# A change to a kernel

A Trainium2 kernel in raw Bass. Each change is traced through the code before it is run; then its result is given, and at the end why.

## The inputs

From the reference program:

~~~python
D_MODEL = 1024
BATCH = 1
SEQ = 512
DEPTH = 2
N_MIXERS = 2
HEAD_DIM = 128
N_MAIN_HEADS = 12
N_MEM_HEADS = 4
N_MEM = 256
INNER = (N_MAIN_HEADS + N_MEM_HEADS) * HEAD_DIM
MAIN_W = N_MAIN_HEADS * HEAD_DIM
MEM_W = N_MEM_HEADS * HEAD_DIM
RET_KEY_DIM = HEAD_DIM // 2
BLOCK_Q = 128
RET_CHUNK = 128
ROPE_BASE = 10000.0
EPS = 1e-6
NEG = -1e30
FOX_IN = 3 * MAIN_W + N_MAIN_HEADS + MEM_W + INNER
RET_IN = 2 * N_MAIN_HEADS * RET_KEY_DIM + MAIN_W + MEM_W + INNER
N_FOX = len(range(0, DEPTH, N_MIXERS))
N_RET = len(range(1, DEPTH, N_MIXERS))
DEPTH_2 = 1
GRID_W = 64
CTX_LEN = 256
D_HYENA = 512
D_GLA = D_MODEL - D_HYENA
GLA_HEADS = 4
GLA_DK = D_GLA // 2
GLA_DV = D_GLA
GLA_HEAD_DK = GLA_DK // GLA_HEADS
GLA_HEAD_DV = GLA_DV // GLA_HEADS
GATE_RANK = 16
GATE_NORMALIZER = 16.0
GLA_CHUNK = 64
SHORT_CONV = 3
FILTER_EMB = 33
FILTER_BANDS = (FILTER_EMB - 1) // 2
FILTER_HIDDEN = 64
FAST_DECAY_PCT = 0.3
SLOW_DECAY_PCT = 1.5
DECAY_TARGET = 1e-2
D_FF = 4 * D_MODEL
def setup_inputs(seed=0):
    out = dict(first_inputs(seed))
    for name, value in second_inputs(seed + 1).items():
        if name != "x":
            out[name + "_2"] = value
    return out
def setup_inputs(seed=0):
    import zlib
    import numpy as np
    out = dict(_drawn_inputs(seed))
    spreads = {}
    factors = {'mem_norm_g': 8.0,
     'ctx_2': 3.322,
     'c_ctx_2': 4.573,
     'conv_b_2': 4.389,
     'gk_w_fwd_2': 3.048,
     'gk_b_fwd_2': 8.0,
     'gk_w_bwd_2': 4.036,
     'gk_b_bwd_2': 8.0,
     'gla_norm_2': 8.0,
     'norm_mlp_2': 3.795}
    for name, (base, spread) in spreads.items():
        noise = np.random.default_rng([zlib.crc32(name.encode()), seed]).standard_normal(out[name].shape)
        drawn = base * np.exp(spread * noise) if base else spread * noise
        out[name] = __import__('jax').numpy.asarray(drawn.astype(out[name].dtype))
    for name, factor in factors.items():
        out[name] = (out[name] * factor).astype(out[name].dtype)
    return out
~~~

## The kernel

This version passes the check below. Parts that the changes do not touch are left out, as marked.

~~~python
import math
from contextlib import ExitStack
import numpy as np
import concourse.bass as bass
from concourse import mybir
ALU = mybir.AluOpType
ACT = mybir.ActivationFunctionType
AX = mybir.AxisListType
F32 = mybir.dt.float32
F32R = mybir.dt.float32r
BF16 = mybir.dt.bfloat16
U32 = mybir.dt.uint32
KB = 1024
BASE = 16640
NRAW, NW = 5, 3
T = 512
MAGIC = 12582912.0
TWO_PI_HI = 6.28125
# ... lines 19 to 24 stand in the diff
for _n, _w in (("g0", 8), ("g1", 8), ("gm", 8), ("gf", 8), ("gmix", 8), ("gmlp", 8), ("gfin", 8),
               ("bada", 48), ("cw", 36), ("cb", 12), ("hb", 4), ("gn", 1), ("bf", 1), ("c", 8),
               ("cc", 8), ("fr", 1), ("fb", 3), ("nt", 4)):
    PAR[_n] = (_at, _w)
    _at += _w
NPAR = _at
OUT2 = tuple((n, kh) for kh in range(2) for n in range(4))
FF = [("up", 0), ("up", 1)]
# ... lines 33 to 118 left out
    def also(self, *name):
        self.marks.at[name] = self, self.n
    def last(self):
        return self, self.n
class Engine:
    def __init__(self, eng):
        self.eng, self.seen = eng, {}
    def wait_ge(self, *marks):
        for m in marks:
            if m and self.seen.get(m[0], 0) < m[1]:
                self.seen[m[0]] = m[1]
                self.eng.wait_ge(m[0].sem, m[1])
class Tally:
    def wait_ge(self, *a):
        pass
    def then_inc(self, *a):
        pass
# ... lines 136 to 189 left out
def build(nc, a, out, stack):
    done = Marks()
# ... lines 192 to 198 left out
    by_pe, by_dve, by_act, by_pool = (signal(n) for n in ("tensor_done", "vector_done", "scalar_done", "gpsimd_done"))
# ... lines 200 to 209 left out
    bank = [psum[:, i, :] for i in range(8)]
# ... lines 211 to 221 left out
    onesr = at("ones", [128, 128], 164.5, F32R)
    ones = onesr[:, :].bitcast(F32)
    mask = at("mask", [128, 128], 165)
    par = at("par", [128, NPAR], 165.5)
    o1 = 165.5 * KB + 4 * ((NPAR + 7) // 8 * 8)
    small = {}
    for n, w in (("eps", 8), ("sc", 8), ("scc", 8), ("mod", 48), ("modc", 16), ("gx", 8), ("gxc", 8), ("gx2", 8), ("gfx", 8),
                 ("mx", 8), ("nmx", 8), ("sum", 8), ("rs", 8), ("cq", 48), ("tq", 16)):
        small[n] = at(n, [128, w], 0, F32, int(o1))
# ... lines 231 to 237 stand in the diff
    cq = small["cq"][:, :].rearrange("p (i h) -> p i h", i=4)
    ada_acc = [at("ada%d" % i, [128, 1024], o) for i, o in enumerate((140, 144, 201.5, 104))]
    C0 = 167.5
    T1, T2 = at("T1", [128, T], C0 + 30), at("T2", [128, T], C0 + 32)
    R = at("R", [128, T], C0 + 38)
    ACC = at("ACC", [128, T], C0 + 24)
    ACC2 = at("ACC2", [128, T], C0 + 22)
# ... lines 245 to 291 left out
    R2 = at("R2", [128, T], C0 + 20)
# ... lines 293 to 311 left out
    RH = [R, at("RH", [128, T], 84)]
# ... lines 313 to 350 left out
    EM_TURN = {("ends", 0, 0): 1, ("ends", 0, 1): 0, ("decays", 0, 0): 1, ("decays", 0, 1): 0,
               ("decays", 1, 0): 1, ("decays", 1, 1): 2, ("ends", 1, 0): 3, ("ends", 1, 1): 0}
    turns = {}
    def temp(*name):
        return (T1, T2)[turns[name] % 2]
    def temp_free(*name):
        return done("temp", turns[name] - 2) if turns[name] > 2 else None
    def tensor(pe):
        free = {i: () for i in range(8)}
        def mm(dst, w, x, start, stop):
            return pe.eng.matmul(dst, w, x, start=start, stop=stop, skip_group_check=True)
        def turn(dst, x):
            return pe.eng.transpose(dst, x, ident[:, :])
        def fold(acc, g, n, h):
            b = 6 + h
            pe.wait_ge(done("ada", g, n), *free[b])
            for j in range(4):
                i = turn(bank[b][:, 128 * j:128 * j + 128], ada_acc[acc][:, 512 * h + 128 * j:512 * h + 128 * j + 128])
# ... lines 369 to 374 left out
        def features(tag, xh, xl, kts, first, last, banks, u, hi=nothing, lo=nothing, by_k=False, hooks=None, kh=0, keep=False):
# ... lines 376 to 469 left out
        def scales(tag, acc, n):
            pe.wait_ge(done("squared", tag), done("ones"), *free[6])
            mm(bank[6][:, 0:n], ones[:, :], acc[:, 0:n], True, True).then_inc(*by_pe("sum", tag))
            free[6] = (done("sum kept", tag),)
            pe.wait_ge(*free[7])
            for t in range(n // 128):
                i = mm(bank[7][:, t:t + 1], acc[:, 128 * t:128 * t + 128], ones[:, 0:1], t == 0, t == n // 128 - 1)
# ... lines 477 to 511 left out
        def mem_turn(l, h):
            pe.wait_ge(done("m probs", l, h))
            for j in range(2):
                b = (4, 7)[j]
                pe.wait_ge(*free[b])
                for i in range(4):
                    e = turn(bank[b][:, 128 * i:128 * i + 128], S4[:, i, 128 * j:128 * j + 128])
                e.then_inc(*by_pe("m turned", l, h, j))
                free[b] = (done("m pt", l, h, j),)
        def mem_attend(l, h):
# ... lines 522 to 526 left out
            free[5] = (done("z used", l, 12 + h),)
# ... lines 528 to 535 left out
        mem_keys(0, 0, 2, lambda: scales("x0", ACC, T))
        mem_keys(0, 1, 3)
        scales("mem", ACC2, 256)
# ... lines 539 to 558 left out
        for i in range(4):
            e = turn(bank[6][:, 128 * i:128 * i + 128], CT[:, 128 * i:128 * i + 128])
        e.then_inc(*by_pe("gates turned"))
        free[6] = (done("cq"),)
# ... lines 563 to 578 left out
        def fox_turn(h):
            pe.wait_ge(done("f probs", h))
            for j in (0, 1, 3, 2):
                b, o = BK[j], 0 if j != 3 else 384
                pe.wait_ge(*free[b])
                for i in range(j, 4):
                    c = o + 128 * (i - j)
                    e = turn(bank[b][:, c:c + 128], Sc[:, OFF_S[i] + 128 * j:OFF_S[i] + 128 * j + 128])
# ... lines 587 to 589 left out
        def fox_attend(h):
# ... lines 591 to 604 left out
            free[5] = (done("z used", 0, h),)
# ... lines 606 to 635 left out
        unit_f(("qm", 2), (0, 1), *hi_lo("x1"), by_k=1, beside=lambda: scales("x1", ACC, T))
# ... lines 637 to 647 left out
        def ret_scores(p):
            def both(*at_once):
# ... lines 650 to 658 left out
            both((0, 0), (0, 1))
            both((1, 0), (1, 1))
            both((2, 0), (3, 1))
            free[PLACE[0][0]] = (done("r pt", 2 * p, 0),)
            free[PLACE[0][2]] = (done("r pt", 2 * p + 1, 0),)
            both((3, 0), (2, 1))
            for j, odd in ((1, 1), (3, 1), (1, 0), (3, 0), (2, 0), (2, 1)):
                free[PLACE[j][2 * odd]] = (done("r pt", 2 * p + odd, j),)
        def ret_attend(h):
# ... lines 668 to 681 left out
            free[b] = (done("z used", 1, h) if h < 11 else done("l", "o", 1, h),)
        def ret_sum(h):
            pe.wait_ge(done("r squared", h), done("ones"), *free[6])
# ... lines 685 to 711 left out
        def filter_norm():
            pe.wait_ge(done("energy", 3), *free[4])
            for c in range(4):
                i = mm(bank[4][:, c:c + 1], EN[:, 128 * c:128 * c + 128], ones[:, 0:1], c == 0, c == 3)
# ... lines 716 to 728 left out
        def phases(tag, x_cos, x_sin, ft, banks, which=range(4)):
# ... lines 730 to 733 left out
                for k in (k0, k0 + 1):
                    mm(bank[b], FTH[:, k, cs, c], xh[:, k, :], k == k0, False)
                    mm(bank[b], FTH[:, k, cs, c], xl[:, k, :], False, False)
                pe.wait_ge(done("dft low"))
                for k in (k0, k0 + 1):
                    i = mm(bank[b], FTL[:, k, cs, c], xh[:, k, :], False, k == k0 + 1)
                i.then_inc(*by_pe("spectrum", tag, ft, n))
# ... lines 741 to 752 stand in the diff
            for n in range(4):
                free[SP_BANKS[ft][n]] = (done("spectrum kept", ft, n),)
        pe.wait_ge(*free[4])
        for k in range(2):
            mm(bank[4][0:1, :], FTH[:, k, 1, 0:1], URH[:, k, :], k == 0, False)
            i = mm(bank[4][0:1, :], FTH[:, k, 1, 0:1], URL[:, k, :], False, k == 1)
        i.then_inc(*by_pe("even sum"))
        free[4] = (done("even sum kept"),)
        def turn_u(c):
            b = 2 + c
            pe.wait_ge(done("u", c), *free[b])
            for k in range(4):
                ut = UT[:, c, :].rearrange("p (n two) -> p two n", two=2)[:, k // 2, 128 * (k % 2):128 * (k % 2) + 128]
                i = turn(bank[b][:, 128 * k:128 * k + 128], ut)
# ... lines 767 to 771 left out
        unit_f(("hx1", 0), (2, 3), *hi_lo("x2"), by_k=2)
# ... lines 773 to 780 left out
        pe.wait_ge(done("squared", "ctx"), *free[4])
        mm(bank[4][:, 0:256], ones[:, :], ACC[:, 0:256], True, True).then_inc(*by_pe("sum", "ctx"))
        free[4] = (done("sum kept", "ctx"),)
# ... lines 784 to 807 left out
        def both_gates(d):
            for n, (b, src, t0) in enumerate(((2, GR, 0), (3, GR, 2), (7, GC, 0))):
                pe.wait_ge(done("bias row", n // 2), done("gk"), *free[b])
# ... lines 811 to 829 left out
        for j in range(2):
            b = 5 + j
            pe.wait_ge(done("kept", ("gk", 0), j), *free[b])
            for k in range(4):
                i = turn(bank[b][:, 128 * k:128 * k + 128], kT[:, j, 128 * k:128 * k + 128])
# ... lines 835 to 843 left out
        def gla_context(i):
            hc = slice(128 * i, 128 * i + 128)
            pe.wait_ge(done("lg", 1, 2), done("masks in"), *free[3])
            for d, seq in enumerate((((0, 4, 0), (0, None, 1), (1, 4, 1)), ((0, 5, 0), (1, 5, 1), (1, None, 0)))):
                for n, (t, mk, s) in enumerate(seq):
                    o = 256 * d + 128 * t
                    e = mm(bank[3][:, o:o + 128], MS[:, mk, :] if mk else ones[:, :], LC[:, d, s, hc], d == 0 and n == 0,
# ... lines 851 to 905 left out
        def gla_sum(i, banks):
            for h in range(2):
                k = 4 + 2 * i + h
                pe.wait_ge(done("g squared", i, h), *free[banks[h]])
# ... lines 910 to 937 left out
        def first_shift():
            pe.wait_ge(done("shift sums"), *free[7])
            for j in range(2):
                i = mm(bank[7][:, j:j + 1], WA[:, 128 * j:128 * j + 128], ones[:, 0:1], j == 0, j == 1)
# ... lines 942 to 956 left out
        def first_tiles():
            pe.wait_ge(done("squared", "x3"), *free[6])
            mm(bank[6], ones[:, :], ACC[:, :], True, False)
        def first_scale():
            pe.wait_ge(done("last square", "x3"))
            mm(bank[6], ones[:, :], temp("last", "x3")[:, :], False, True).then_inc(*by_pe("sum", "x3"))
            by_pe.also("temp", turns["last", "x3"])
# ... lines 964 to 1013 left out
        def turn_out(t, half):
            b = END_BANKS[half][t]
            pe.wait_ge(*free[b], *((done("sums read"),) if b == 6 else ()))
            for k in range(4 * half, 4 * half + 4):
                pe.wait_ge(done("weighted", k))
                i = turn(bank[b][:, 128 * (k % 4):128 * (k % 4) + 128], XG[:, k, 128 * t:128 * t + 128])
            i.then_inc(*by_pe("turned out", t, half))
        pe.wait_ge(*free[6])
        for src, mark, last in ((ACC, done("squared", "x5"), False), (temp("last", "x5"), None, True)):
            pe.wait_ge(mark)
            for t in range(4):
                if last:
                    pe.wait_ge(done("last square half", t // 2))
                i = mm(bank[6][:, t:t + 1], src[:, 128 * t:128 * t + 128], ones[:, 0:1], not last and t == 0, last and t == 3)
# ... lines 1028 to 1035 left out
    def vector(dve):
        eng = dve.eng
        tt, ts = eng.tensor_tensor, eng.tensor_scalar
        now = {"q read": None, "s read": None, "pt read": None, "nmx free": None, "z read": None, "v read": None}
        ada_last, ada_free, silu = {}, {}, []
        def stt(dst, x, s, y, op0, op1):
            return eng.scalar_tensor_tensor(out=dst, in0=x, scalar=s, in1=y, op0=op0, op1=op1)
        count = [0]
        def turn(*name):
            count[0] += 1
            turns[name] = count[0]
            return temp(*name)
        def temp_used(*name):
            by_dve.also("temp", turns[name])
# ... lines 1050 to 1070 left out
        def ada(i, g, k):
            for n, acc in enumerate(ada_targets(g)):
# ... lines 1073 to 1076 left out
                else:
                    dve.wait_ge(done("raw", i), ada_last[acc])
                    stt(ada_acc[acc][:, :], x, c[:, k:k + 1], ada_acc[acc][:, :], ALU.mult, ALU.add).then_inc(*by_dve())
# ... lines 1080 to 1093 left out
        def add_square(tag, k, n, first=False, last=False, acc=ACC, free=None):
            q = turn("square", tag, k)
# ... lines 1096 to 1103 left out
            if last:
                by_dve.also("squared", tag)
        def scaled_low(tag, k, src, g, xh, xl):
            dve.wait_ge(done("h", tag, k))
            stt(xl[:, k, :], src[:, k, :], g, xh[:, k, :].bitcast(F32), ALU.mult, ALU.subtract).then_inc(*by_dve("l", tag, k))
        def store_q(tag, j, scale, rx):
            dve.wait_ge(done("unit", tag, j), done("scale", rx), now["q read"])
            stt(Qt[:, j, :], bank[j], -QSCALE, scale[:, :], ALU.mult, ALU.mult).then_inc(*by_dve("q", tag, j))
            by_dve.also("kept", tag, j)
        def gate_in(tag, j, dst, scale, rx):
            t = turn("gate", tag, j)
# ... lines 1115 to 1117 left out
            stt(dst, t[:, :], 1.0, dst, ALU.add, ALU.mult).then_inc(*by_dve("gated", tag, j))
            temp_used("gate", tag, j)
        def gate_plain(tag, j, b, dst):
            t = turn("gate", tag, j)
            dve.wait_ge(done("tanh", tag, j), *wide)
            stt(dst, t[:, :], 1.0, bank[b], ALU.add, ALU.mult).then_inc(*by_dve("gated", tag, j))
# ... lines 1124 to 1146 left out
        def finish(l, tile, out, gate, gated, b):
            t = turn("out", l, tile)
            dve.wait_ge(out, gated)
            dve.wait_ge(temp_free("out", l, tile))
            stt(t[:, :], bank[b], 0.5, gate, ALU.mult, ALU.mult).then_inc(*by_dve("z used", l, tile))
            now["z read"] = by_dve.last()
            if low_by_dve(l, tile):
                dve.wait_ge(done("h", "o", l, tile), now["z read"])
                tt(OL[:, tile, :], t[:, :], OH[:, tile, :].bitcast(F32), ALU.subtract).then_inc(*by_dve("l", "o", l, tile))
                temp_used("out", l, tile)
        def mem_attend(l, h):
            now["pt read"] = done("m out", l, h)
            tag = ("zm", 2 * l + h // 2)
            finish(l, 12 + h, done("m out", l, h), Zt[:, h % 2, :], done("gated", tag, h % 2), 5)
        def mem_keep(l, j, b):
# ... lines 1162 to 1168 stand in the diff
        for k in range(8):
            scaled_low("x0", k, X, P("g0", k), HH, HL)
        dve.wait_ge(done("consts"))
        eng.tensor_copy(onesr[:, :], onesf[:, :]).then_inc(*by_dve("ones"))
        feed.split_next()
        feed.take()
        for k in range(8):
            add_square("x0", k, T, k == 0, k == 7)
# ... lines 1177 to 1180 left out
        for kh in range(2):
            feed.take()
            for k in range(4 * kh, 4 * kh + 4):
                add_square("mem", k, 256, k == 0, k == 7, ACC2)
        for j in range(2):
            store_q(("qm", 0), j, R, "x0")
        feed.unit()
        dve.wait_ge(done("unit", "forget", 0), done("scale", "x0"))
        tt(CT[:, :], bank[4], R[:, :], ALU.mult).then_inc(*by_dve("kept", "forget", 0))
# ... lines 1190 to 1202 left out
        for j in range(2):
            gate_in(("zm", 0), j, Zt[:, j, :], R, "x0")
# ... lines 1205 to 1210 left out
        eng.tensor_tensor_scan(CT[:, :], ones[:, 0:1].to_broadcast([128, T]), CB[:, :], 0.0, ALU.mult,
# ... lines 1212 to 1219 left out
        for j in range(2):
            store_q(("qm", 1), j, R, "x0")
# ... lines 1222 to 1229 left out
        for j in range(2):
            gate_in(("zm", 1), j, Zt[:, j, :], R, "x0")
# ... lines 1232 to 1238 left out
        def fox_begin(h):
            for i in (3, 2, 0, 1):
# ... lines 1241 to 1244 left out
                if i:
                    stt(s[:, 0:n - 128], bank[b][:, o:o + n - 128], cq[:, i, h:h + 1], CB[:, 0:n - 128], ALU.subtract,
                        ALU.subtract).then_inc(*by_dve())
                dve.wait_ge(done("masked", h))
                stt(s[:, n - 128:n], bank[b][:, o + n - 128:o + n], cq[:, i, h:h + 1], CM[:, n - 128:n], ALU.subtract,
# ... lines 1250 to 1276 left out
        for p in range(6):
            feed.take()
            for j in range(2):
                dve.wait_ge(done("unit", ("fk", p), j), now["q read"] if p else None)
                tt(Kt[:, j, :], bank[j], R[:, :], ALU.mult).then_inc(*by_dve("kept", ("fk", p), j))
# ... lines 1282 to 1288 left out
            for j in range(2):
                store_q(("fq", p), j, R, "x0")
# ... lines 1291 to 1296 left out
            for t in range(3):
# ... lines 1298 to 1300 left out
                stt(VL[:, t, :], bank[t // 2][:, 256 * (t % 2):256 * (t % 2) + 256], rcol[:, 2 + t:3 + t],
# ... lines 1302 to 1305 left out
            for j in range(2):
                gate_in(("fz", p), j, Zt[:, j, :], R, "x0")
# ... lines 1308 to 1312 left out
        def project_out(l, steps):
            tag = ("x1", "x2")[l]
# ... lines 1315 to 1321 left out
            def squares(t):
                add_square(tag, t, T, t == 0, t == 7, free=free)
                if l == 1:
                    add_square("x2 gf", t, T, t == 0, t == 7, ACC2)
# ... lines 1326 to 1367 left out
        def rotate(p):
            read = done("r scored", p - 1, 2, 1) if p else done("m scored", 1, 3, 3)
            t = turn("rotate q", p)
            dve.wait_ge(done("kept", ("rqk", p), 0), turned, temp_free("rotate q", p))
# ... lines 1372 to 1378 left out
            t = turn("rotate k", p)
            dve.wait_ge(temp_free("rotate k", p))
# ... lines 1381 to 1390 left out
        def values_low(p, t):
            dve.wait_ge(done("rv high", p, 2 * (t // 2) + 1), done("r out", 2 * p - 1) if p else done("m out", 1, 3))
            stt(RVL[:, t, :], bank[t // 2][:, 256 * (t % 2):256 * (t % 2) + 256], rcol[:, 2 + t:3 + t],
# ... lines 1394 to 1411 left out
        def ret_square(h):
            dve.wait_ge(done("r square", h))
            tt(OL[:, h, :], SQ[:, :], OH[:, h, :].bitcast(F32), ALU.subtract).then_inc(*by_dve("r squared", h))
        def ret_norm(h):
            gated = done("gated", ("rz", h // 2), h % 2)
            dve.wait_ge(done("r scale", h), gated)
            tt(R[:, :], R[:, :], Zt[:, h % 2, :], ALU.mult).then_inc(*by_dve())
            if h < 11:
                finish(1, h, by_dve.last(), R[:, :], None, (5, 7)[h % 2])
                return
            dve.wait_ge(by_dve.last())
            stt(bank[7], bank[7], 0.5, R[:, :], ALU.mult, ALU.mult).then_inc(*by_dve("z used", 1, h))
            dve.wait_ge(done("h", "o", 1, h), done("z used", 1, h))
# ... lines 1425 to 1444 left out
        def filter_layer(l):
# ... lines 1446 to 1451 left out
            for part in (TWO_PI_HI, TWO_PI_LO):
                dve.wait_ge(by_dve.last())
                stt(FH[:, :], FA[:, :], -part, FH[:, :], ALU.mult, ALU.add).then_inc(*by_dve())
# ... lines 1455 to 1489 left out
        steps = {(0, 0): [lambda: ret_norm(10), lambda: ret_square(11)], (0, 1): [lambda: ret_norm(11)], (3, 1): [filter_norm]}
        for i, at_step in enumerate(((0, 3), (1, 0), (1, 1))):
            steps[at_step] = [lambda i=i: filter_layer(i)]
        for i, at_step in enumerate(((2, 0), (2, 1), (2, 2), (3, 0))):
            steps[at_step] = [lambda i=i: filter_taps(i)]
        steps[(1, 3)] = [lows_of_taps]
        steps[(2, 1)].insert(0, lambda: taps_low(0))
        steps[(2, 2)].insert(0, lambda: taps_low(1))
# ... lines 1498 to 1503 stand in the diff
        m = by_dve.last()
        stt(gx2[:, :], mod[:, 32:40], 1.0, P("gmlp", 0, 8), ALU.add, ALU.mult).then_inc(*by_dve())
        dve.wait_ge(m)
        tt(gfx[:, :], gx[:, :], P("gf", 0, 8), ALU.mult).then_inc(*by_dve())
        stt(gxc[:, :], modc[:, 8:16], 1.0, P("gmix", 0, 8), ALU.add, ALU.mult).then_inc(*by_dve("gains"))
        def keep_spectrum(ft):
            for n in (1, 3):
                dve.wait_ge(done("spectrum", "filter", ft, n))
                eng.tensor_copy(KS[:, 4 * ft + n, :], bank[SP_BANKS[ft][n]]).then_inc(*by_dve("spectrum kept", ft, n))
        def normed(tag, src, gain, scale, n, bias, xh, xl):
            def low(k):
                t = temp("normed", tag, k)
                dve.wait_ge(done("h", tag, k), done("even sum") if tag == "x2" and k > 3 else None)
                stt(xl[:, k, 0:n], t[:, 0:n], bias[:, k:k + 1], xh[:, k, 0:n].bitcast(F32), ALU.add,
                    ALU.subtract).then_inc(*by_dve("l", tag, k))
                temp_used("normed", tag, k)
            for k in range(8):
                t = turn("normed", tag, k)
                dve.wait_ge(temp_free("normed", tag, k))
                stt(t[:, 0:n], src[:, k, 0:n], gain[:, k:k + 1], scale[:, 0:n], ALU.mult,
                    ALU.mult).then_inc(*by_dve("normed", tag, k))
                if k:
# ... lines 1526 to 1545 stand in the diff
        def conv(tag, j, b, c, dst):
            b3, d3 = (v.rearrange("p (r w) -> p r w", w=64) for v in (bank[b], dst))
            dve.wait_ge(done("conv", tag, j))
            stt(d3[:, :, 1:64], b3[:, :, 0:63], P("cw", c), d3[:, :, 1:64], ALU.mult, ALU.add).then_inc(*by_dve())
            dve.wait_ge(by_dve.last())
            stt(d3[:, :, 0:63], b3[:, :, 1:64], P("cw", 24 + c), d3[:, :, 0:63], ALU.mult, ALU.add).then_inc(*by_dve("kept", tag, j))
        def keep_u(c):
            s = slice(128 * c, 128 * c + 128)
# ... lines 1554 to 1556 left out
        for half in range(2):
# ... lines 1558 to 1566 left out
            for j in range(2):
                c = 2 * half + j
                t = turn("conv", c)
# ... lines 1570 to 1575 left out
        for k in range(8):
            add_square("ctx", k, 256, k == 0, k == 7, free=done("sum", "x2"))
# ... lines 1578 to 1633 left out
        dve.wait_ge(done("gains"), done("scale", "ctx"))
        normed("ctx", CX, gxc, R, 256, modc, CH, CL)
        feed.unit()
        def hyena_out(c):
            t = turn("hyena", c)
            dve.wait_ge(done("inverse kept", c))
            stt(t[:, :], UT[:, c, :], P("hb", c), t[:, :], ALU.mult, ALU.add).then_inc(*by_dve())
# ... lines 1641 to 1650 left out
        for n, x in enumerate((GR, GC)):
            dve.wait_ge(done("kept", ("latent", "latent ctx")[n], 0))
            eng.memset(x[64:65, :], 1.0).then_inc(*by_dve("bias row", n))
        for j in range(2):
            gate_plain(("og", 0), j, 2 + j, OG[:, j, :])
        def both_gates(d):
            tiles = [turn("decay", d, n) for n in range(2)] + [T3]
            for n, (b, dst) in enumerate(((2, LG[:, d, 0:2, :]), (3, LG[:, d, 2:4, :]), (7, LC[:, d, :, :]))):
                dve.wait_ge(done("decay log", d, n), *wide)
                stt(dst.rearrange("p t n -> p (t n)"), bank[b], 0.0, tiles[n][:, :], ALU.min,
# ... lines 1661 to 1665 left out
        eng.tensor_copy(kT[:, 1, :], bank[1]).then_inc(*by_dve("kept", ("gk", 0), 1))
# ... lines 1667 to 1688 left out
        def gla_step(i, n):
            for d in range(2):
                last = 64 * (n if d == 0 else 7 - n) + (63 if d == 0 else 0)
                dve.wait_ge(done("step", i, n, 1), done("state", i, d, n), done("ep", i, d))
                stt(SS[d][:, n + 1, :], SS[d][:, n, :], EP[i][d][:, last:last + 1], bank[6 + d][:, 0:256], ALU.mult,
# ... lines 1694 to 1702 left out
        def gla_square(i, h):
            k, t = 4 + 2 * i + h, turn("g square", i, h)
            dve.wait_ge(done("g square", i, h))
            tt(YL[:, k, :], t[:, :], YH[:, k, :].bitcast(F32), ALU.subtract).then_inc(*by_dve("g squared", i, h))
            temp_used("g square", i, h)
        def gla_norm(i, h, banks):
            head = 2 * i + h
            dve.wait_ge(done("g scale", i, h), done("gated", ("og", i), h))
            stt(RH[h][:, :], RH[h][:, :] if i else bank[banks[h]], P("gn"), OG[:, head, :], ALU.mult,
                ALU.mult).then_inc(*by_dve("g weight", i, h))
            t = turn("g out", i, h)
            dve.wait_ge(by_dve.last(), temp_free("g out", i, h))
            stt(t[:, :], bank[4 + h], 0.5, RH[h][:, :], ALU.mult, ALU.mult).then_inc(*by_dve("g out", i, h))
        def gla_low(i, h):
            k, t = 4 + 2 * i + h, temp("g out", i, h)
# ... lines 1718 to 1767 left out
        for k in range(8):
# ... lines 1769 to 1771 left out
            else:
                dve.wait_ge(by_dve.last())
                stt(WA[:, :], x, sh, WA[:, :], ALU.mult, ALU.add).then_inc(*by_dve())
        by_dve.also("shift sums")
        def out2_keep(n):
            for j in range(2):
                t, b = 2 * n + j, OUT_BANKS[n][j]
                dve.wait_ge(done("unit", ("out2", n), j), done("x2 scaled"))
                stt(X[:, t, :], bank[b], mod[:, 16 + t:17 + t], X[:, t, :], ALU.mult, ALU.add).then_inc(*by_dve("kept", ("out2", n), j))
                if t == 7:
                    turn("last", "x3")
# ... lines 1783 to 1798 left out
        def norm_half(ks, kh):
            def low(k):
                dve.wait_ge(done("h", "x4", k))
                stt(HL[:, k, :], bank[4 + k % 2], mod[:, 24 + k:25 + k], HH[:, k, :].bitcast(F32), ALU.add,
                    ALU.subtract).then_inc(*by_dve("l", "x4", k))
            for k in ks:
                dve.wait_ge(done("scale rows", "x3"), done("l", "x4", k - 2) if k > 1 else None, *(done("half", ("up", 0), kh, j) for j in range(2)))
                stt(bank[4 + k % 2], X[:, k, :], gx2[:, k:k + 1], bank[7], ALU.mult, ALU.mult).then_inc(*by_dve("x4", k))
# ... lines 1807 to 1810 left out
        for j in range(2):
            dve.wait_ge(done("unit", ("up", 0), j), done("scale", "x3"))
            tt(E[j][:, :], bank[j], R[:, :], ALU.mult).then_inc(*by_dve("kept", ("up", 0), j))
# ... lines 1814 to 1826 left out
        def x_sums(kh):
# ... lines 1828 to 1832 left out
            stt(XS[1][:, 0, :, :], b22, -1.0, b12, ALU.mult, ALU.subtract).then_inc(*by_dve())
# ... lines 1834 to 1842 left out
        def seven(u):
# ... lines 1844 to 1853 left out
            for j in (1, 0):
                k = 2 * (u % 2) + j
                t = turn("hidden", u // 2, k)[:, :].rearrange("p (a c) -> p a c", a=2)
                dve.wait_ge(done("relu", u // 2, k))
                stt(t, of_seven(j), 0.0, t, ALU.max, ALU.mult).then_inc(*by_dve("f", u // 2, k))
                by_dve.also("kept", ("up", u), j)
        def up(u):
# ... lines 1861 to 1867 left out
            for j in range(2):
                k = 2 * (u % 2) + j
                t = turn("hidden", g, k)
# ... lines 1871 to 1881 left out
        def down(g, n):
            for j in range(2):
# ... lines 1884 to 1887 left out
                if g == 7 and t == 7:
                    for h in range(2):
                        c = slice(256 * h, 256 * h + 256)
                        stt(X[:, t, c], bank[DOWN_BANKS[n % 2][j]][:, c], mod[:, 40 + t:41 + t], X[:, t, c], ALU.mult, ALU.add).then_inc(*by_dve("last tile", h))
                    by_dve.also("kept", ("down", g, n), j)
                    turn("last", "x5")
                    continue
                stt(X[:, t, :], bank[DOWN_BANKS[n % 2][j]], mod[:, 40 + t:41 + t], X[:, t, :], ALU.mult, ALU.add).then_inc(*by_dve("kept", ("down", g, n), j))
# ... lines 1896 to 1911 left out
    def scalar(act):
        eng = act.eng
        now = {"s read": None, "sm free": None, "pt read": None, "v read": None, "sq free": None, "tables": None}
        def fn(dst, src, f, **k):
            return eng.activation(dst, src, f, **k)
        def copy(dst, src):
            return eng.activation(dst, src, ACT.Copy)
        def tables(name):
            if now["tables"] != name:
                now["tables"] = name
                eng.preload_act_table_set(name)
# ... lines 1923 to 1939 left out
        def square(tag, k, src, n, *marks, scale=1.0):
            q = temp("square", tag, k)
            act.wait_ge(*marks, temp_free("square", tag, k))
            fn(q[:, 0:n], src, ACT.Square, scale=scale).then_inc(*by_act("square", tag, k))
        def last_square(tag, src, mark):
            q = temp("last", tag)
            act.wait_ge(mark, temp_free("last", tag))
            fn(q[:, :], src, ACT.Square).then_inc(*by_act("last square", tag))
        def scales(tag, n, dst, c, free=None):
            b = bank[6]
            tables(LOGS)
            act.wait_ge(done("sum", tag), done("eps"), free)
            fn(dst, b[:, 0:n], ACT.Ln, scale=1.0 / 1024, bias=eps[:, 0:1]).then_inc(*by_act("sum kept", tag))
# ... lines 1953 to 1955 left out
            fn(rc, bank[7][:, 0:n // 128], ACT.Ln, scale=1.0 / 1024, bias=eps[:, 0:1]).then_inc(*by_act("sum col kept", tag))
# ... lines 1957 to 1960 left out
        def rstd(mark, kept, made, b, n, dst, dim, *free):
            tables(LOGS)
            act.wait_ge(mark, done("eps"), *free)
            fn(dst, bank[b][:, 0:n], ACT.Ln, scale=1.0 / dim, bias=eps[:, 0:1]).then_inc(*by_act(*kept))
            act.wait_ge(by_act.last())
            fn(dst, dst, ACT.Exp, scale=-0.5).then_inc(*by_act(*made))
        def tanh_kept(tag, j, dst):
            t = temp("gate", tag, j)
            tables(TANHS)
            act.wait_ge(done("kept", tag, j), temp_free("gate", tag, j))
            fn(t[:, :], dst, ACT.Tanh, scale=0.5).then_inc(*by_act("tanh", tag, j))
        def tanh_bank(tag, j, b):
            t = temp("gate", tag, j)
            tables(TANHS)
            act.wait_ge(done("unit", tag, j), temp_free("gate", tag, j))
            fn(t[:, :], bank[b], ACT.Tanh, scale=0.5).then_inc(*by_act("tanh", tag, j))
        def mem_begin(l, h):
            act.wait_ge(done("m least", l, h), now["s read"], now["sm free"])
            for i in range(4):
                fn(S4[:, i, :], bank[2 + i // 2][:, 256 * (i % 2):256 * (i % 2) + 256], ACT.Exp, bias=nmx[:, i:i + 1],
# ... lines 1981 to 1986 left out
        def finish(l, tile):
            t = temp("out", l, tile)
            act.wait_ge(done("z used", l, tile))
# ... lines 1990 to 2012 left out
        scales("x0", T, R[:, :], 2)
# ... lines 2014 to 2016 left out
        fn(CB[:, :], CT[:, :], ACT.Abs, bias=P("bf")).then_inc(*by_act("gate abs"))
# ... lines 2018 to 2020 left out
        tables(TANHS)
# ... lines 2022 to 2024 left out
        tables(LOGS)
        act.wait_ge(m, done("eps"))
        fn(CB[:, :], CB[:, :], ACT.Ln, bias=one).then_inc(*by_act("gate log"))
# ... lines 2028 to 2050 left out
        def fox_begin(h):
            for i in (3, 2, 0, 1):
                s = Sc[:, OFF_S[i]:OFF_S[i] + 128 * (i + 1)]
                act.wait_ge(done("f least", h, i), now["sm free"])
                fn(s, s, ACT.Exp, bias=nmx[:, i:i + 1], scale=-1.0, accum_out=sm[:, i:i + 1]).then_inc(*by_act("f exp", h, i))
# ... lines 2056 to 2099 left out
        def project_out(l, steps):
            tag = ("x1", "x2")[l]
            def squares(n, j):
                t, m = 2 * n + j, done("kept", ("out", l, n), j)
                square(tag, t, X[:, t, :], T, m, now["pt read"])
                if l == 1:
                    square("x2 gf", t, X[:, t, :], T, m, scale=P("gf", t))
# ... lines 2107 to 2140 left out
        def ret_square(h):
# ... lines 2142 to 2145 left out
            now["sq free"] = done("r squared", h)
        def ret_rstd(h):
            rstd(done("r sum", h), ("r sum kept", h), ("r scale", h), 6, T, R[:, :], 128,
                 *((done("z used", 1, h - 1),) if h else (done("f out", 11), done("gated", ("fz", 5), 1))))
# ... lines 2150 to 2192 left out
        def filter_layer(l):
            act.wait_ge(done("phase", l))
            now["tables"] = None
            fn(FH[:, :], FH[:, :], ACT.Sin).then_inc(*by_act("sine", l))
            if l == 2:
                act.wait_ge(by_act.last(), done("r squared", 11))
# ... lines 2199 to 2201 left out
        def filter_taps(t):
            tables(LOGS)
# ... lines 2204 to 2215 left out
        def filter_norm():
            tables(LOGS)
            act.wait_ge(done("energy sum"))
            fn(chs, bank[4][:, 0:4], ACT.Ln, bias=eps[:, 0:1]).then_inc(*by_act("energy kept"))
# ... lines 2220 to 2228 left out
        def last_finish():
            act.wait_ge(done("z used", 1, 11))
# ... lines 2231 to 2237 left out
        project_out(1, steps)
        def keep_spectrum(ft):
            for n in (0, 2):
                act.wait_ge(done("spectrum", "filter", ft, n), done("unit", ("out", 1, 3), 1))
                copy(KS[:, 4 * ft + n, :], bank[SP_BANKS[ft][n]]).then_inc(*by_act("spectrum kept", ft, n))
        def normed_high(tag, n, bias, xh):
            for k in range(8):
                t = temp("normed", tag, k)
# ... lines 2246 to 2257 stand in the diff
        def conv(tag, j, b, c, dst, *marks):
            act.wait_ge(done("unit", tag, j), *marks)
            fn(dst, bank[b], ACT.Identity, scale=P("cw", 12 + c), bias=P("cb", c)).then_inc(*by_act("conv", tag, j))
        def keep_u(c):
            act.wait_ge(done("u turned", c), done("even sum"), done("normed", "x2", 7))
            copy(UKH[:, :, 128 * c:128 * c + 128], bank[2 + c].rearrange("p (k q) -> p k q", k=4)).then_inc(*by_act("uk high", c))
        for half in range(2):
            o = 2 - 2 * half
            feed.unit()
            for j in range(2):
                conv(("hx1", half), j, o + j, 4 + 2 * half + j, X1[:, j, :], done("sum", "x2"), done("energy", 3),
                     done("even sum"), done("sum", "x2 gf"), done("u", 1) if half else None)
# ... lines 2270 to 2273 left out
            for j in range(2):
                c = 2 * half + j
                conv(("hv", half), j, j, 8 + c, temp("conv", c)[:, :], temp_free("conv", c))
# ... lines 2277 to 2284 left out
        rstd(done("sum", "ctx"), ("sum kept", "ctx"), ("scale", "ctx"), 4, 256, R[:, 0:256], 1024, done("x2 scaled"))
# ... lines 2286 to 2295 left out
        def hyena_out(c):
            t = temp("hyena", c)
            act.wait_ge(done("inverse", c), done("filter scale"), temp_free("hyena", c))
# ... lines 2299 to 2312 left out
        def both_gates(d):
            tiles = [temp("decay", d, n) for n in range(2)] + [T3]
            tables(LOGS)
            for n, b in enumerate((2, 3, 7)):
                act.wait_ge(done("gate", d, n), temp_free("decay", d, n) if n < 2 else done("lg", 0, 2) if d else None)
# ... lines 2318 to 2322 left out
            for n, t in enumerate(tiles):
                fn(t[:, :], t[:, :], ACT.Ln, bias=one).then_inc(*by_act("decay log", d, n))
# ... lines 2325 to 2336 left out
        def gla_ends(i, d):
            turn = EM_TURN["ends", i, d]
            free = {(1, 0): done("unit", ("og", 1), 1), (1, 1): done("ki", 0, 1)}.get((i, d))
            act.wait_ge(done("ends", i, d), free)
            fn(EM[turn][:, :], bank[6 + d], ACT.Exp, scale=0.0625).then_inc(*by_act("ends kept", i, d))
# ... lines 2342 to 2352 left out
        def gla_square(i, h):
            k, t = 4 + 2 * i + h, temp("g square", i, h)
            act.wait_ge(done("across", 1) if i else done("within", 0, 1, h), temp_free("g square", i, h))
# ... lines 2356 to 2358 left out
        def gla_rstd(i, banks):
            tables(LOGS)
            for h in range(2):
                act.wait_ge(done("g sum", i, h), done("g out", 0, h) if i else done("unit", ("og", 1), 1))
                fn(RH[h][:, :], bank[banks[h]], ACT.Ln, scale=1.0 / 128, bias=eps[:, 0:1]).then_inc(*by_act("g sum kept", i, h))
# ... lines 2364 to 2366 left out
        def gla_norm(i, h):
            k, t = 4 + 2 * i + h, temp("g out", i, h)
# ... lines 2369 to 2416 left out
        def first_scale():
            tables(LOGS)
            act.wait_ge(done("sum", "x3"))
            fn(R[:, :], bank[6], ACT.Ln, scale=1.0 / 1024, bias=eps[:, 0:1]).then_inc(*by_act("sum kept", "x3"))
            act.wait_ge(by_act.last(), done("shift kept"))
            fn(bank[7], R[:, :], ACT.Exp, scale=-0.5).then_inc(*by_act("scale rows", "x3"))
            fn(R[:, :], R[:, :], ACT.Exp, scale=-0.5).then_inc(*by_act("scale", "x3"))
        feed.unit(first_scale)
        def norm_high(ks):
            for k in ks:
                act.wait_ge(done("x4", k))
                fn(HH[:, k, :], bank[4 + k % 2], ACT.Identity, bias=mod[:, 24 + k:25 + k]).then_inc(*by_act("h", "x4", k))
        norm_high(range(0, 4))
        for j in range(2):
            act.wait_ge(done("kept", ("up", 0), j), done("shift kept"))
            fn(E[j][:, :], E[j][:, :], ACT.Relu, bias=SH[:, j:j + 1]).then_inc(*by_act("relu", 0, j))
# ... lines 2433 to 2440 left out
        def up(u):
            feed.unit()
            g = u // 2
            if u >= SEVEN:
                act.wait_ge(done("seven", u, 1, 0), done("kept", ("up", u - 1), 0) if u > SEVEN else done("x sums", 1))
                copy(PS[:, 0, :], bank[2][:, 256:512]).then_inc(*by_act("first product", u))
                for j in (1, 0):
                    k = 2 * (u % 2) + j
                    act.wait_ge(done("seven summed", u, j), temp_free("hidden", g, k))
                    fn(temp("hidden", g, k)[:, :].rearrange("p (a c) -> p a c", a=2), of_seven(j), ACT.Relu).then_inc(*by_act("relu", g, k))
                for k in (2 * (u % 2) + 1, 2 * (u % 2)):
                    high(g, k, temp("hidden", g, k))
# ... lines 2453 to 2455 left out
            for j in range(2):
                k = 2 * (u % 2) + j
                t = temp("hidden", g, k)
                act.wait_ge(done("unit", ("up", u), j), temp_free("hidden", g, k))
# ... lines 2460 to 2466 left out
            for k in (2 * (u % 2), 2 * (u % 2) + 1) if u > 1 else ():
                high(g, k, temp("hidden", g, k))
# ... lines 2469 to 2471 left out
        def down(g, n):
            if (g, n) == (7, 0):
                fn(sm[:, 0:1], one, ACT.Sqrt).then_inc(*by_act())
            if (g, n) != (0, 0):
                feed.take()
            for j in range(2):
                t, m = 2 * n + j, done("kept", ("down", g, n), j)
                if g == 7 and t == 7:
                    q = temp("last", "x5")
                    act.wait_ge(temp_free("last", "x5"))
# ... lines 2482 to 2493 left out
        fn(col[:, 0:4], bank[6][:, 0:4], ACT.Sqrt, scale=1.0 / 1024, bias=eps[:, 0:1]).then_inc(*by_act("root"))
# ... lines 2495 to 2504 left out
    def gpsimd(pool):
        tt = pool.eng.tensor_tensor
# ... lines 2507 to 2522 left out
        def finish(l, tile):
            if not low_by_dve(l, tile):
                t = temp("out", l, tile)
                pool.wait_ge(done("h", "o", l, tile), done("z used", l, tile))
                tt(OL[:, tile, :], t[:, :], OH[:, tile, :].bitcast(F32), ALU.subtract).then_inc(*by_pool("l", "o", l, tile))
                by_pool.also("temp", turns["out", l, tile])
# ... lines 2529 to 2535 left out
        for k in range(8):
            q = temp("square", "mem", k)
            pool.wait_ge(done("mem in", k // 4), temp_free("square", "mem", k))
# ... lines 2539 to 2605 left out
        for c in (1, 2):
            t = temp("hyena", c)
            pool.wait_ge(done("h", "y", c), done("hyena", c))
            tt(YL[:, c, :], t[:, :], YH[:, c, :].bitcast(F32), ALU.subtract).then_inc(*by_pool("l", "y", c))
            by_pool.also("temp", turns["hyena", c])
# ... lines 2611 to 2639 left out
        def up(u):
            feed.unit()
            g = u // 2
            for k in (1, 0) if u >= SEVEN else (0, 1):
                k += 2 * (u % 2)
                if low(g, k, temp("hidden", g, k)):
                    by_pool.also("temp", turns["hidden", g, k])
# ... lines 2647 to 2787 left out
    done.complete = True
# ... lines 2789 to 2804 left out
def constants():
# ... lines 2806 to 2840 left out
    return dict(dft=dft, idft=idft, fz=fz, masks=masks, dec=dec, rot=rot, cst=np.concatenate([ident, np.ones((128, 128), np.float32), mask], 1))
def layout(x):
# ... lines 2843 to 2854 left out
    for k, v in (("g0", n["norm_g"][0]), ("g1", n["norm_g"][1]), ("gm", n["mem_norm_g"]), ("gf", n["final_norm_g"]),
# ... lines 2856 to 2910 left out
~~~

## The check

Each version is built for the chip and then run in the instruction-level simulator with its race detector on. The run must end, and the outputs must be finite and agree with the reference within bounds. A version can fail by a data race, a semaphore race, a deadlock, NaN or inf, wrong values, a read of memory that it has not written, or a refusal by the build. The simulator fills memory that was never written with NaN and refuses most reads of bytes that still belong to an earlier tile.

## Change 1, to the kernel above

~~~diff
--- before.py
+++ after.py
@@ -19,6 +19,7 @@
 TWO_PI_LO = 2.0 * math.pi - 6.28125
 PI_BELOW = 3.1415925
 QSCALE = 1.0 / math.sqrt(128.0)
+EPS = 1e-6
 LOGS, TANHS = "natural_log_exp_and_others", "exp_and_others"
 PAR = {}
 _at = 0
@@ -231,7 +232,7 @@
         o1 += 4 * w
     assert o1 <= 167.5 * KB, o1
     eps, mod, modc = small["eps"], small["mod"], small["modc"]
-    one = eps[:, 1:2]
+    one, eps2 = eps[:, 1:2], eps[:, 2:3]
     nmx, sm, rs = small["nmx"], small["sum"], small["rs"]
     gx, gxc, gx2, gfx = small["gx"], small["gxc"], small["gx2"], small["gfx"]
     rcol, chs, SH, col = small["tq"], small["tq"][:, 0:4], small["rs"], small["tq"]
@@ -741,12 +742,12 @@
         pe.wait_ge(done("energy", 3), done("taps low", 3))
         phases("filter", (URH, URL), (USH, USL), 0, SP_BANKS[0], (0, 1))
         feed.split_next()
+        pe.wait_ge(done("both squared", "x2"), *free[7])
+        mm(bank[7], ones[:, :], ACC2[:, :], True, True).then_inc(*by_pe("sum", "x2 gf"))
+        free[7] = (done("sum kept", "x2 gf"),)
         pe.wait_ge(done("squared", "x2"), *free[6])
         mm(bank[6], ones[:, :], ACC[:, :], True, True).then_inc(*by_pe("sum", "x2"))
         free[6] = (done("sum kept", "x2"),)
-        pe.wait_ge(done("squared", "x2 gf"), *free[7])
-        mm(bank[7], ones[:, :], ACC2[:, :], True, True).then_inc(*by_pe("sum", "x2 gf"))
-        free[7] = (done("sum kept", "x2 gf"),)
         phases("filter", (URH, URL), (USH, USL), 0, SP_BANKS[0], (2, 3))
         phases("filter", (URH, URL), (USH, USL), 1, SP_BANKS[1])
         for ft in range(2):
@@ -1162,7 +1163,8 @@
             dve.wait_ge(done("unit", ("km", l, j), 0), done("scale", "mem"))
             tt(km[l][:, 2 * j:2 * j + 2, :], bank[b].rearrange("p (n t) -> p n t", n=2),
                RM[:, 0:1, :].to_broadcast([128, 2, 256]), ALU.mult).then_inc(*by_dve("kept", ("km", l, j), 0))
-        eng.memset(eps[:, 0:1], 1e-6).then_inc(*by_dve())
+        eng.memset(eps[:, 0:1], EPS).then_inc(*by_dve())
+        eng.memset(eps2, EPS * EPS).then_inc(*by_dve())
         eng.memset(one, 1.0).then_inc(*by_dve("eps"))
         eng.memset(Z0[:, :], 0.0).then_inc(*by_dve("zeros"))
         feed.split_next()
@@ -1498,6 +1500,8 @@
         steps[(3, 0)].insert(0, lambda: taps_low(2))
         steps[(3, 1)][:0] = [lambda: taps_low(3), dft_low]
         project_out(1, steps)
+        dve.wait_ge(done("squared", "x2"), done("squared", "x2 gf"))
+        stt(ACC2[:, :], ACC[:, :], EPS, ACC2[:, :], ALU.mult, ALU.add).then_inc(*by_dve("both squared", "x2"))
         x2_done = by_dve.last()
         dve.wait_ge(done("ada done", 5, 0))
         stt(gx[:, :], mod[:, 8:16], 1.0, P("gmix", 0, 8), ALU.add, ALU.mult).then_inc(*by_dve())
@@ -1526,20 +1530,14 @@
                     low(k - 1)
             low(7)
         feed.split_next()
-        t = turn("second scale")
-        dve.wait_ge(done("scale", "x2"), temp_free("second scale"))
-        tt(t[:, :], R[:, :], R[:, :], ALU.mult).then_inc(*by_dve())
-        dve.wait_ge(by_dve.last(), done("sum", "x2 gf"))
-        tt(t[:, :], bank[7], t[:, :], ALU.mult).then_inc(*by_dve("sum kept", "x2 gf"))
         keep_spectrum(0)
-        dve.wait_ge(done("second scale"))
-        tt(R2[:, :], R2[:, :], R[:, :], ALU.mult).then_inc(*by_dve())
-        dve.wait_ge(by_dve.last(), x2_done)
+        dve.wait_ge(done("second scale"), x2_done, done("gains"))
         normed("x2", X, gfx, R2, T, mod, HH, HL)
         keep_spectrum(1)
         dve.wait_ge(done("even sum"), done("spectrum kept", 0, 2))
         eng.tensor_copy(KS[0:1, 2, :], bank[4][0:1, :]).then_inc(*by_dve("even sum kept"))
         def scale_x(ks):
+            dve.wait_ge(done("scale", "x2"))
             for k in ks:
                 stt(X[:, k, :], X[:, k, :], P("gf", k), R[:, :], ALU.mult, ALU.mult).then_inc(*by_dve())
             by_dve.also("x2 scaled")
@@ -2246,12 +2244,12 @@
                 act.wait_ge(done("normed", tag, k), done("even sum") if tag == "x2" and k > 3 else None)
                 fn(xh[:, k, 0:n], t[:, 0:n], ACT.Identity, bias=bias[:, k:k + 1]).then_inc(*by_act("h", tag, k))
         feed.split_next()
-        rstd(done("sum", "x2"), ("sum kept", "x2"), ("scale", "x2"), 6, T, R[:, :], 1024, done("z used", 1, 11))
-        act.wait_ge(done("sum kept", "x2 gf"))
-        fn(R2[:, :], temp("second scale")[:, :], ACT.Ln, scale=1.0 / 1024, bias=eps[:, 0:1]).then_inc(*by_act())
-        by_act.also("temp", turns["second scale",])
+        tables(LOGS)
+        act.wait_ge(done("sum", "x2 gf"), done("eps"))
+        fn(R2[:, :], bank[7], ACT.Ln, scale=1.0 / 1024, bias=eps2).then_inc(*by_act("sum kept", "x2 gf"))
         act.wait_ge(by_act.last())
         fn(R2[:, :], R2[:, :], ACT.Exp, scale=-0.5).then_inc(*by_act("second scale"))
+        rstd(done("sum", "x2"), ("sum kept", "x2"), ("scale", "x2"), 6, T, R[:, :], 1024, done("z used", 1, 11))
         keep_spectrum(0)
         normed_high("x2", T, mod, HH)
         keep_spectrum(1)
~~~

### Trace

1. The diff, hunk by hunk.
 - A module constant `EPS`.
 - `eps2`, column 2 of the 8-wide `eps` tile.
 - Tensor queue: the bank 7 sum of ACC2 moves ahead of the bank 6 sum of ACC and waits for a new mark, "both squared".
 - Vector: two memsets with new values, one of them new.
 - Vector: a new op after `project_out(1, steps)` folds `EPS * ACC` into ACC2 in place. `x2_done` now names it.
 - Vector: the "second scale" temp turn, its three products and their waits are removed. `done("gains")` is added before `normed`, and a wait on "scale x2" inside `scale_x`.
 - Scalar: R2 comes straight from bank 7 with bias `eps2`, ahead of the `rstd` that writes R.

2. Is the arithmetic the same? Let S be the bank 6 sum and S2 the old bank 7 sum. The old R was (S/1024+e)^-0.5, and the old R2 was (S2·R²/1024+e)^-0.5 · R. That equals (S2/1024 + e/R²)^-0.5, and e/R² = e·S/1024 + e². The new bank 7 holds S2 + e·S. It goes through `scale=1.0 / 1024, bias=eps2` with eps2 = e² = 1e-12, then Ln, then Exp at -0.5. The two agree exactly in algebra. 1e-12 is an ordinary fp32 value. The removed factor R is already inside, so dropping `tt(R2, R2, R)` is right.

3. Who writes `eps2` before the read? `eng.memset(eps2, EPS * EPS).then_inc(*by_dve())` stands between the memset of column 0 and the one marked "eps". The vector mark "eps" is a later count of the same semaphore, so `act.wait_ge(done("sum", "x2 gf"), done("eps"))` covers it. The operand is `[128, 1]`, the form `one` already takes as a bias. The columns 0, 1 and 2 are disjoint and the tile is 8 wide. Whether a left-out line uses column 2 is not printed.

4. The new op: `stt(ACC2, ACC, EPS, ACC2, mult, add)`. It has two SBUF tensor inputs, both starting at partition 0, so the same-quadrant rule in the Trainium skill's VectorE page is met. The output is at the same addresses as in1, element for element. That page also warns that a same-engine read after write needs a semaphore. `dve.wait_ge(done("squared", "x2"), done("squared", "x2 gf"))` stands before the op, and both marks are set by `by_dve.also` on the last squares. Both final accumulations have therefore landed.

5. Does anything read ACC2 early? The only printed reader after the fold is `mm(bank[7], ones, ACC2, True, True)`, behind `pe.wait_ge(done("both squared", "x2"), *free[7])`. ACC is now read by the vector op as well as by tensor. The next writer of ACC is `add_square("ctx", ..., free=done("sum", "x2"))`. On tensor, "sum x2" follows "sum x2 gf", which waited for "both squared", so the vector read is finished by then. The scalar `conv` into X1 also waits for `done("sum", "x2")` and `done("sum", "x2 gf")`. Both readers of both accumulators are covered.

6. Bank 7. Its earlier user, `z used 1 11`, is in `free[7]` through `done("l", "o", 1, h)`, which is still waited for. The new reader is scalar: `fn(R2, bank[7], Ln ...)` after "sum x2 gf", incrementing "sum kept x2 gf". `free[7]` names that mark, so a later tensor write waits for scalar as it did for vector. The old vector read of bank 7 is gone, so one engine reads it. Bank 6 keeps its pair of marks.

7. Can the new order deadlock? Tensor waits for "both squared". Vector reaches that after `project_out(1, steps)`, whose tensor units were queued earlier. Vector then waits for "ada done" and, in `keep_spectrum(0)`, for phases (1) and (3). Phases (2, 3) on tensor come after the two sums and may need bank 6 or 7, thus "sum kept x2 gf" and "sum kept x2". Scalar gives the first after "sum x2 gf", and the second after "sum x2" and `z used 1 11`. No wait printed there leads back to a vector instruction after "both squared". Old scalar needed vector between its two parts; that link has been removed. `split_next` on each engine is not printed, but its place in each queue stays between the same neighbours, except for the vector fold, which sits before it.

8. R2 is written earlier. Is R2's storage (187.5 KB, 2 KB long) still in use by something? The old write came after scalar's `done("sum kept", "x2 gf")`, itself behind "sum x2 gf". The new one comes after "sum x2 gf", which follows "both squared" and hence every vector count up to the end of `project_out`, and follows `done("energy", 3)` and `done("taps low", 3)` through tensor. Vector work between the two points is the gains and `split_next`. The gains touch small tiles; the contents of `split_next` are left out. R2 then ends exactly where ACC2 begins (189.5 KB), so the printed tiles do not overlap. Other tenants of that range stand in lines not shown.

9. R2's readers: `dve.wait_ge(done("second scale"), x2_done, done("gains"))` stands before `normed("x2", X, gfx, R2, ...)`. "second scale" is incremented by the Exp on scalar, after `act.wait_ge(by_act.last())` on the Ln. "gains" is the mark of the last small op, after the gfx product, so gfx has landed; the removed tt used to give that cover. X's last write precedes `x2_done`.

10. R's readers. `normed` no longer needs R. `scale_x` reads it after its own `dve.wait_ge(done("scale", "x2"))`. The overwrite of R by `rstd(... "ctx" ...)` waits for `done("x2 scaled")`. The writer `rstd` keeps `done("z used", 1, 11)`, so the old R of `ret_norm(11)` has been read. `tables(LOGS)` is called before the new Ln, so the right function set is active.

11. Temp turns. Removing `turn("second scale")` and its `by_act.also("temp", ...)` takes out the number and its mark together. All later numbers drop by one, which swaps T1 and T2 for every later user. Is that safe? `normed x2 0` now waits, through `temp_free`, for the turn two back, "square x2 7", and `normed 1` for "square x2 gf 7"; both get marks in `add_square`. Later users, such as `temp("last", "x3")` and the decay tiles, look up `turns` by name and follow the swap. A left-out line that ties T1 or T2 to a fixed parity, or a buffer laid over one of the two, would show here; none is printed.

12. No name stays behind: `done("second scale")` is now only the scalar mark, and no printed line calls `temp("second scale")`.

13. Weighing. The algebra is exact and every printed new access has a mark ahead of it. The riskiest new access is the in-place fold of ACC into ACC2 read by tensor, closed by `pe.wait_ge(done("both squared", "x2"), *free[7])`. What remains is the T1/T2 swap and the earlier R2 write against unseen tenants. The forecast is a pass.

Verdict before the run: it passes the check (chance of passing: 83 in 100).

### Result

The version passed the check.

## Why change 1 passed

A near version failed with a data race:

~~~text
RaceCondition: Single-core race (core 0)
READ(gfx_73) without proper synchronization with prior op WRITE(gfx_73) which is DVE instruction #916, but this READ is only synchronized with DVE instructions through #914.
Prior Instruction I-11594 : DVE TensorTensor wait:S[vector_done]>=914 out=[dt.float32@gfx_73_set:[[8, 128], [1, 8]]] in=[dt.float32@gx_70_set:[[8, 128], [1, 8]], dt.float32@par_64_set+24:[[182, 128], [1, 8]]] op=AluOpType.mult  update:S[vector_done]++1
[cut]
~~~

From that version to this one:

~~~diff
--- before.py
+++ after.py
@@ -1532,5 +1532,5 @@
         feed.split_next()
         keep_spectrum(0)
-        dve.wait_ge(done("second scale"), x2_done)
+        dve.wait_ge(done("second scale"), x2_done, done("gains"))
         normed("x2", X, gfx, R2, T, mod, HH, HL)
         keep_spectrum(1)
~~~

The easiest place to break was the first `normed("x2", X, gfx, R2, T, mod, HH, HL)`, whose products read `gfx[:, k:k + 1]`. The write of gfx, `tt(gfx[:, :], gx[:, :], P("gf", 0, 8), ALU.mult)`, carries only an anonymous vector count, and `x2_done` is taken before it. Before the change, the removed product `tt(R2[:, :], R2[:, :], R[:, :], ALU.mult)` and its `dve.wait_ge(by_dve.last(), x2_done)` stood in front of `normed`; that wait on the newest vector count covered every earlier vector write, gfx included. Without it, `done("gains")`, the mark on the gxc op just after gfx, has to do so.

The near version differs only in lacking that mark. Its message names the pair: the write of `gfx_73` is DVE instruction #916, while the read is synchronized with DVE only through #914. The message gives the rule the checker applied, and the Trainium skill's VectorE page agrees that a same-engine read after write needs a semaphore, its pipeline flush being no fence.

The fold is ordered too: `dve.wait_ge(done("squared", "x2"), done("squared", "x2 gf"))` stands before it, and tensor waits for "both squared".

On a chip. No chip run of this version is shown, and a pass in the simulator leaves that open.

The trace in hindsight. The forecast was right. Step 9 decided it: it names "gains" as covering gfx and says the removed product used to give that cover. Step 13, however, ranks the fold as the riskiest new access, while the near run broke at gfx.

Step 8 holds in "the printed tiles do not overlap": R2 takes 187.5 to 189.5, ACC2 begins at 189.5, and no other tile whose address is printed reaches that range. Two side remarks are wrong, without effect on the verdict. Step 1 speaks of two memsets with new values, but column 0 still gets 1e-6, now spelled `EPS`. Step 7 says that `split_next` keeps the same neighbours, but what follows it changed on all three queues of the diff: the bank 7 sum on tensor, `keep_spectrum(0)` on vector and the Ln into R2 on scalar.

Steps 8 and 11 left doubts over unseen tenants of R2 and the T1/T2 swap; the pass settles them for the simulator. Step 7 rested partly on the unprinted `split_next`.

To carry over. When a change removes an op whose wait on the engine's newest count stood before a consumer, list every earlier unmarked write on that engine that the consumer reads, and check that a remaining wait reaches past each.
